# A change to a kernel

A Trainium2 kernel in Tile. Each change is traced through the code before it is run; then its result is given, and at the end why.

## The inputs

From the reference program:

~~~python
D_MODEL = 1024
BATCH = 1
SEQ = 512
DEPTH = 1
GRID_W = 64
CTX_LEN = 256
N_ADA = 9
FFN_HIDDEN = 2816
D_HYENA = 512
HYENA_N_PROJ = 3
SHORT_CONV_W = 3
FILTER_EMB_BANDS = 16
FILTER_EMB_DIM = 1 + 2 * FILTER_EMB_BANDS
FILTER_HIDDEN = 64
FILTER_INNER = 2
FILTER_OUT_SCALE = 0.02 * FILTER_HIDDEN ** -0.5
DECAY_TARGET = 1e-2
FAST_DECAY_PCT = 0.3
SLOW_DECAY_PCT = 1.5
N_DIFF_HEADS = 4
DIFF_HEAD_DIM = 64
D_DIFF = N_DIFF_HEADS * 2 * DIFF_HEAD_DIM
D_MIX = D_HYENA + D_DIFF
D_IN = HYENA_N_PROJ * D_HYENA + 3 * D_DIFF
ROPE_BASE = 10000.0
Q_BLOCK = 128
RMS_EPS = 1e-6
SUBLN_EPS = 1e-5
kernel_name = 'hybrid_hyena_diffattn_dit_layer'
_drawn_inputs = setup_inputs
def setup_inputs(seed: int = 0) -> dict:
    key = jax.random.key(seed)
    ks = jax.random.split(key, 24)
    def nrm(k, shape, s):
        return s * jax.random.normal(k, shape, jnp.float32)
    return {
        'x': nrm(ks[0], (BATCH, SEQ, D_MODEL), 1.0),
        'c': nrm(ks[1], (BATCH, D_MODEL), 1.0),
        'ctx': nrm(ks[2], (BATCH, CTX_LEN, D_MODEL), 1.0),
        'c_ctx': nrm(ks[3], (D_MODEL,), 1.0),
        'ada_w': nrm(ks[4], (DEPTH, D_MODEL, N_ADA * D_MODEL), 0.5 * D_MODEL ** -0.5),
        'ada_b': nrm(ks[5], (DEPTH, N_ADA * D_MODEL), 0.01),
        'norm_g': 1.0 + nrm(ks[6], (DEPTH, 3, D_MODEL), 0.02),
        'ffn_w_gate': nrm(ks[7], (DEPTH, 2, D_MODEL, FFN_HIDDEN), D_MODEL ** -0.5),
        'ffn_w_up': nrm(ks[8], (DEPTH, 2, D_MODEL, FFN_HIDDEN), D_MODEL ** -0.5),
        'ffn_w_down': nrm(ks[9], (DEPTH, 2, FFN_HIDDEN, D_MODEL), FFN_HIDDEN ** -0.5),
        'w_in': nrm(ks[10], (DEPTH, D_MODEL, D_IN), D_MODEL ** -0.5),
        'w_out': nrm(ks[11], (DEPTH, D_MIX, D_MODEL), D_MIX ** -0.5),
        'hyena_conv_w': nrm(ks[12], (DEPTH, SHORT_CONV_W, HYENA_N_PROJ * D_HYENA), SHORT_CONV_W ** -0.5),
        'hyena_conv_b': nrm(ks[13], (DEPTH, HYENA_N_PROJ * D_HYENA), 0.01),
        'filt_w1': nrm(ks[14], (DEPTH, FILTER_EMB_DIM, FILTER_HIDDEN), FILTER_EMB_DIM ** -0.5),
        'filt_b1': nrm(ks[15], (DEPTH, FILTER_HIDDEN), 0.1),
        'filt_w_inner': nrm(ks[16], (DEPTH, FILTER_INNER, FILTER_HIDDEN, FILTER_HIDDEN), FILTER_HIDDEN ** -0.5),
        'filt_b_inner': nrm(ks[17], (DEPTH, FILTER_INNER, FILTER_HIDDEN), 0.1),
        'filt_sin_freq': 1.0 + nrm(ks[18], (DEPTH, FILTER_HIDDEN), 0.02),
        'filt_w_out': nrm(ks[19], (DEPTH, FILTER_HIDDEN, 2 * D_HYENA), FILTER_OUT_SCALE),
        'hyena_bias': nrm(ks[20], (DEPTH, D_HYENA), 1.0),
        'diff_lambda': nrm(ks[21], (DEPTH, 4, DIFF_HEAD_DIM), 0.1),
        'diff_subln_g': 1.0 + nrm(ks[22], (DEPTH, 2 * DIFF_HEAD_DIM), 0.02),
        'final_g': 1.0 + nrm(ks[23], (D_MODEL,), 0.02),
    }
def setup_inputs(seed=0):
    import zlib
    import numpy as np
    out = dict(_drawn_inputs(seed))
    spreads = {}
    factors = {'ada_b': 3.94,
     'norm_g': 5.761,
     'hyena_conv_b': 8.0,
     'filt_w1': 2.822,
     'filt_b1': 8.0,
     'filt_b_inner': 8.0,
     'filt_sin_freq': 8.0,
     'filt_w_out': 2.951,
     'diff_subln_g': 64.0,
     'final_g': 8.087,
     'diff_lambda': 8.0}
    for name, (base, spread) in spreads.items():
        noise = np.random.default_rng([zlib.crc32(name.encode()), seed]).standard_normal(out[name].shape)
        drawn = base * np.exp(spread * noise) if base else spread * noise
        out[name] = __import__('jax').numpy.asarray(drawn.astype(out[name].dtype))
    for name, factor in factors.items():
        out[name] = (out[name] * factor).astype(out[name].dtype)
    return out
~~~

## The kernel

This version passes the check below. Parts that the changes do not touch are left out, as marked.

~~~python
import math
import numpy as np
import concourse.bass as bass
import concourse.tile as tile
from concourse import mybir
from concourse.masks import make_identity
from concourse._compat import with_exitstack
from contextlib import ExitStack
F32 = mybir.dt.float32
F32R = mybir.dt.float32r
AF = mybir.ActivationFunctionType
ALU = mybir.AluOpType
AX = mybir.AxisListType
PSUM = bass.MemoryType.PSUM
P = 128
D = 1024
KT = D // P
TL = 512
TC = 256
TT = TL + TC
# ... lines 21 to 26 stand in the diff
HC = 256
NL = 512
HEADS = 4
# ... lines 30 to 36 stand in the diff
SMALL, ZONE_F = 2049, 7008
START = """
x P P A P x Apv Av Av M P R0g Av Apv R0v M R0v Agpv Bg x R0v R1 Agpv B Ev M Bg B Ap R1g R1 Bv f0 R0 f0 M Av R0
Av f0 R1gv f1 R1v f0 M Bv R0v f0 Agv f1 A A M M f1 R0g R1gv B R1 Agp f1 R0v Av R1v M f0 R1v f1 f1 R0 f1 f0 f0
R1v f1
"""
SIDE = (4, 2)
SCHEDULE = """
Gv Z G G Z G Z Z Z G Z Z Z G Cg I0 Dg I0 I1 T0 T0 I1 S0 Cg Dgv T0 C S0 C Cg C X0 S0 T1 T1 S1g X0 S0 T1 Y0 Q0
Y0 Q0v S1g X1 S1g K0 X1 V0v S1 V0v Y1 V0 Y1 K0 L s00 s00 s01 Q1 w00 s01 s02 w01 Q1g V1 a00 K1 s02 a00 s03 s03
w02 w03 a00 V1 K1 s10 V1 a01 s10 Q2 s11 w10 a01 a01 s11 Q2g K2 s12 w11 s12 s13 a10 K2 a10 a10 s13 w12 w13 s20
Q3g s20 J w20 s21 Q3 K3 a11 H0 a11 s21 w21 a11 K3v s30 s30 s31 H0g s31 a20 a20 w30 H0 a20 s22 H0 s22 w31 a30
s23 a30 s23 n00g n00 w22 w23 H0 n10 a30 H0g n20g n10g n20 H0 n30 s32 s32 n30 s33 a21 n00g n20 n30g a21 n10 s33
H0g w32 W0 W0g a21 W0g W0 W0 W0 W0g W0g w33 H1g H1g H1 a31 N0 N0g H1 N0g n01gv a31 a31 N0 H1g H1g N0 n21 N0
n11 H1 H1g n31 n01 F n21g n11 n31g n31v n01 Fg n11 n21v W1g W1 W1g W1 W1 W1g W1v W1g N1g N1g N1 Fv N1g N1v N1
# ... lines 52 to 61 left out
class Arena:
    def __init__(self, ap, words, zone=0):
        self.parts, self.clock = [(0, words, ap)], 0
        self.words, self.zone = words, zone
        self.free = [(0, words - zone, 0)] + ([(words - zone, words, 0)] if zone else [])
        self.low = words
# ... lines 68 to 75 left out
    def get(self, words, at=None):
        words = (words + 7) // 8 * 8
        small = words < SMALL and self.zone > 0
        best = None
        segs = self.free
        runs = []
        for s, e, t in segs:
            if runs and runs[-1][-1][1] == s:
                runs[-1].append((s, e, t))
            else:
                runs.append([(s, e, t)])
        for run in runs:
            lo, hi = run[0][0], run[-1][1]
            if hi - lo < words:
                continue
            for start in (lo, hi - words):
                t = max(tt for s, e, tt in run if s < start + words and e > start)
                inside = start >= self.words - self.zone and self.zone > 0
                key = (small != inside, hi - lo != words, t)
                if best is None or key < best[0]:
                    best = (key, start)
        if at is not None:
            cover = sum(max(0, min(e, at + words) - max(s, at)) for s, e, _ in segs)
            best = (None, at) if cover == words else None
        if best is None:
            raise MemoryError(f"arena: no {words} words in {segs}")
        a, b = best[1], best[1] + words
        rest = []
        for s, e, t in segs:
            if e <= a or s >= b:
                rest.append((s, e, t))
                continue
            if s < a:
                rest.append((s, a, t))
            if e > b:
                rest.append((b, e, t))
        self.free = sorted(rest)
        self.low = min(self.low, sum(e - s for s, e, _ in self.free))
        return Block(self, a, b)
    def put(self, *blocks):
        for b in blocks:
            ar = b.arena
            ar.clock += 1
            ar.free = sorted(ar.free + [(b.a, b.b, ar.clock)])
# ... lines 120 to 122 left out
    def v(self, *dims):
        n = math.prod(dims)
        assert n <= self.b - self.a
        ap = self.arena.view(self.a, self.a + n)
        if len(dims) == 1:
            return ap
        names = "abcde"[:len(dims)]
        kw = {x: d for x, d in zip(names[1:], dims[1:])}
        return ap.rearrange(f"p ({' '.join(names)}) -> p {' '.join(names)}", **kw)
class Ring:
    def __init__(self, arena, n, words):
        self.blocks = [arena.get(words) for _ in range(n)]
        self.i = 0
    def next(self):
        self.i += 1
        return self.blocks[(self.i - 1) % len(self.blocks)]
@with_exitstack
def dit_layer(ctx: ExitStack, tc: tile.TileContext, a, out):
    nc = tc.nc
    V, S, G, T = nc.vector, nc.scalar, nc.gpsimd, nc.tensor
    const = ctx.enter_context(tc.tile_pool(name="const", bufs=1))
    dram = ctx.enter_context(tc.tile_pool(name="dram", bufs=1, space=bass.MemoryType.DRAM))
    ps = ctx.enter_context(tc.tile_pool(name="ps", bufs=1, space=PSUM))
    def bank2(name):
        return ps.tile([P, 1024], F32, tag="two", name=name, bufs=2)
    def bank1(name):
        return ps.tile([P, 512], F32, tag="one", name=name, bufs=4)
# ... lines 150 to 169 left out
    hg = const.tile([P, 2, 2, KT], F32, name="hg")
    A = Arena(const.tile([P, ARENA_F], F32, name="arena_f"), ARENA_F, ZONE_F)
    R = Arena(const.tile([P, ARENA_R], F32R, name="arena_r"), ARENA_R)
    sL_b, sC_b = A.get(KT * TL), A.get(KT * TC)
    sL, sC = sL_b.v(KT, TL), sC_b.v(KT, TC)
    def s_seg(seg):
        t0, n, st = seg
        return sL[:, :, t0:t0 + n] if st == 0 else sC[:, :, t0 - TL:t0 - TL + n]
    r_raw, r_h, r_l = Ring(A, 2, 2048), Ring(R, 3, 1024), Ring(R, 3, 1024)
# ... lines 179 to 185 left out
    def split(hi, lo, src, eng=V):
        S.copy(hi, src)
        eng.tensor_tensor(out=lo, in0=src, in1=hi.bitcast(F32), op=ALU.subtract)
    def stream(src, width=1024):
        raw = r_raw.next()
        nc.sync.dma_start(raw.v(2 * width), src)
        res = []
        for c in range(2):
            h, l = r_h.next().v(width), r_l.next().v(width)
            split(h, l, raw.v(2, width)[:, c, :], aux["lo"])
            res.append((h, l))
        return res
    def mm3(out_, lh, ll, rh, rl, start, stop):
        T.matmul(out_, lh, rh, start=start, stop=False)
        T.matmul(out_, lh, rl, start=False, stop=False)
        T.matmul(out_, ll, rh, start=False, stop=stop)
    def finish_mods(j, st, src):
        s0 = PC["ada_b"][0] + 8 * j
        V.tensor_tensor(out=mod[:, st, j, :], in0=src, in1=prm[:, s0:s0 + 8], op=ALU.add)
# ... lines 205 to 210 left out
    def first_mods(ring, slots, rows):
        banks = []
        def products():
            for i in range(KT):
                t = bank1(f"ada_a{i}")
                banks.append(t)
                for c in range(2):
# ... lines 218 to 220 left out
                    terms = [(cs4, h), (cs4, l)]
                    if aux["plain"]:
                        terms = [(cs0, w)]
# ... lines 224 to 230 left out
        def places():
            for i in range(KT):
# ... lines 233 to 238 left out
                V.tensor_reduce(out=red, in_=t[:, 256:264].rearrange("p (j h s) -> p j s h", j=2, h=2),
                                axis=AX.X, op=ALU.add)
# ... lines 241 to 248 left out
    def ada_sum(j, st, acc):
        red_b = A.get(KT)
        red = red_b.v(KT)
        for half in range(2):
            pt = bank1(f"ada_ps{j}_{st}{half}")
            for n in range(4):
                T.transpose(pt[:, n * P:(n + 1) * P], acc[:, (4 * half + n) * P:(4 * half + n + 1) * P], ident)
            V.tensor_reduce(out=red[:, 4 * half:4 * half + 4], in_=pt.rearrange("p (n k) -> p n k", k=P),
                            axis=AX.X, op=ALU.add)
        finish_mods(j, st, red)
        A.put(red_b)
    def ada_steps(js):
        ring = Ring(A, 2, D)
        for j in js:
            streams = (0, 1) if j < 5 else (0,)
            acc_b = [A.get(D) for _ in streams]
            for k in range(KT):
                w = ring.next().v(D)
                nc.sync.dma_start(w, a["ada"][j - 2, :, k, :])
                for st in streams:
                    acc, sc = acc_b[st].v(D), cs[:, k, st:st + 1]
                    if k == 0:
                        V.tensor_scalar(out=acc, in0=w, scalar1=sc, scalar2=None, op0=ALU.mult)
                    else:
                        V.scalar_tensor_tensor(out=acc, in0=w, scalar=sc, in1=acc, op0=ALU.mult, op1=ALU.add)
                if k % 2:
                    yield
            for st in streams:
                ada_sum(j, st, acc_b[st].v(D))
            A.put(*acc_b)
            yield
        A.put(*ring.blocks)
    def rinv_of(mean_ps, eps_col, n, tmp=A):
        rb, tb = tmp.get(n), tmp.get(n)
        r, t = rb.v(n), tb.v(n)
        e = eps_t[:, eps_col:eps_col + 1]
        S.activation(r, mean_ps, AF.Abs_reciprocal_sqrt, bias=e)
        V.scalar_tensor_tensor(out=t, in0=mean_ps, scalar=e, in1=r, op0=ALU.add, op1=ALU.mult)
        V.scalar_tensor_tensor(out=t, in0=t, scalar=-0.5, in1=r, op0=ALU.mult, op1=ALU.mult)
        V.scalar_tensor_tensor(out=r, in0=t, scalar=1.5, in1=r, op0=ALU.add, op1=ALU.mult)
        tmp.put(tb)
        return rb
    def rms_sum(seg, n_add=KT, tmp=A, eng=V):
        s, n = s_seg(seg), seg[1]
        acc_b, sq = tmp.get(n), [tmp.get(n) for _ in range(2)]
        S.activation(acc_b.v(n), s[:, 0, :], AF.Square)
        for k in range(1, KT):
            S.activation(sq[k % 2].v(n), s[:, k, :], AF.Square)
            if k < n_add:
                eng.tensor_tensor(out=acc_b.v(n), in0=acc_b.v(n), in1=sq[k % 2].v(n), op=ALU.add)
        return [acc_b] + (sq if n_add == KT else [sq[(KT - 1) % 2], sq[KT % 2]]), n_add
    def rms_rinv(seg, name, blocks, n_add, tmp=A):
        n = seg[1]
        m = bank1(f"ms_{name}")[:, :n]
        left = KT - n_add
# ... lines 304 to 307 left out
    def modulate(seg, nidx, uh, ul, k, y, rb):
        t0, n, st = seg
        sc, sh = gsc[:, st, nidx, k:k + 1], mod[:, st, 3 * nidx, k:k + 1]
        hi, lo = uh[:, k, t0:t0 + n], ul[:, k, t0:t0 + n]
        V.scalar_tensor_tensor(out=y, in0=s_seg(seg)[:, k, :], scalar=sc, in1=rb.v(n), op0=ALU.mult, op1=ALU.mult)
        S.activation(hi, y, AF.Identity, bias=sh)
# ... lines 314 to 318 left out
    def adaln(seg, nidx, u, name):
        n = seg[1]
        sums = rms_sum(seg)
# ... lines 322 to 352 left out
        V.tensor_tensor(out=lo, in0=t[1], in1=e, op=ALU.add)
        V.tensor_tensor(out=hi, in0=e, in1=t[1], op=ALU.subtract)
# ... lines 355 to 384 left out
    def filter_spectrum():
# ... lines 386 to 395 left out
        for half in range(2):
            for lt in range(4):
# ... lines 398 to 402 left out
                for d in range(2):
                    V.tensor_tensor(out=hd[:, d, :], in0=hp[:, d, :], in1=dec, op=ALU.mult)
                if lt == 0:
                    V.memset(hd[0:1, 1, :], 0.0)
                for i, op in enumerate((ALU.add, ALU.subtract)):
                    t = t_r.next().v(HC)
                    aux["ew"].tensor_tensor(out=t, in0=hd[:, 0, :], in1=hd[:, 1, :], op=op)
                    split(s_b[i][0].v(4, HC)[:, lt, :], s_b[i][1].v(4, HC)[:, lt, :], t)
                if half and lt == 3:
                    A.put(flt["h"], flt["w"], *dec_r.blocks, *hd_r.blocks, *t_r.blocks)
                yield
            for ft in range(2):
                t = dft_fwd(fw, lambda par, trig, m: [b.v(4, HC)[:, 2 * par + m, :] for b in s_b[trig]],
                            ft, [bank1(f"dft_k{half}{ft}{i}") for i in range(2)])
                sp_b = sp_r.next()
                sp = sp_b.v(2, 2 * HC)
                combine(t, sp[:, 0, :], sp[:, 1, :])
                nc.gpsimd.dma_start(kspec_d[half, ft], sp_b.v(4, HC))
# ... lines 421 to 457 stand in the diff
                split(ah[:, fi, :], al[:, fi, :], act)
                side(f0 + fi)
            if last:
                A.put(*act_b.blocks)
            def down(i, wh, wl, d, seg):
                t0, n, st = seg
                t = bank1(f"dn{idx}{g}{i}{d}")[:, :n]
                for f in range(nf):
                    mm3(t, wh[:, f, :], wl[:, f, :], ah[:, f, t0:t0 + n], al[:, f, t0:t0 + n], f == 0, f == nf - 1)
# ... lines 467 to 473 stand in the diff
                    wgt = stream(wsrc[dp], nf * P)
                    for d2 in range(2):
                        wh, wl = [w.rearrange("p (f d) -> p f d", f=nf) for w in wgt[d2]]
                        d = 2 * dp + d2
                        for i, seg in enumerate(segs):
                            down(i, wh, wl, d, seg)
                A.put(ah_b, al_b)
            else:
                A.put(*u_b)
                wd_b = [R.get(nf * D, wd_at + i * nf * D) for i in range(2)]
                wdh, wdl = [b.v(4, 2, nf, P) for b in wd_b]
                for dp in range(4):
                    raw = r_raw.next()
                    nc.sync.dma_start(raw.v(2 * nf * P), wsrc[dp])
                    split(wdh[:, dp], wdl[:, dp], raw.v(2, nf, P))
                after = before_last()
                for i, seg in enumerate(tail_segs):
                    for d in range(KT):
                        if i and d == 0:
                            yield
                        down(i, wdh[:, d // 2, d % 2], wdl[:, d // 2, d % 2], d, seg)
                        if i == len(tail_segs) - 1 and d == KT - 1:
                            A.put(ah_b, al_b, *wd_b)
                        if i:
# ... lines 498 to 503 stand in the diff
    split(cs4[:, :, 0:2], cs4[:, :, 2:4], cs)
    S.copy(cs0[:, :, 0:2], cs)
    u_b = [R.get(KT * TT, U_AT + i * KT * TT) for i in range(2)]
    uh, ul = u_b[0].v(KT, TT), u_b[1].v(KT, TT)
    spec = filter_spectrum()
    act_b = Ring(A, 2, TT)
    with tc.tile_pool(name="early", bufs=1) as early:
        E = Arena(early.tile([P, ARENA_R2], F32, name="arena_e"), ARENA_R2)
        ada_ring, rows = Ring(E, 3, 1024), Ring(E, 1, 256)
        spare = r_raw.blocks[1]
        ada_ring.blocks += [Block(A, spare.a + i * 1024, spare.a + (i + 1) * 1024) for i in range(2)]
        y_r = [Ring(E, 2, TL), Ring(E, 2, TC)]
        slots = [(r_h.blocks[2].v(1024), r_l.blocks[2].v(1024)), [b.v(KT * TT)[:, KT * TT - 1024:] for b in u_b]]
        first = {}
# ... lines 518 to 521 left out
            nc.sync.dma_start(sC, a["ctxT"])
            yield
        def first_norm(i):
            seg = (SEG_L, SEG_C)[i]
            sums = rms_sum(seg, tmp=E, eng=aux["ew"])
            yield
            rb = rms_rinv(seg, f"a{i}", *sums, tmp=E)
            yield
            for k in range(KT):
                y = y_r[i].next().v(seg[1])
# ... lines 532 to 538 stand in the diff
            for k in range(KT):
                for m in range(2):
                    if m not in first:
                        first[m] = bank2(f"gu0{m}")
                    wh, wl = first["w"][m]
                    mm3(first[m][:, t0:t0 + n], wh[:, k, :], wl[:, k, :], uh[:, k, t0:t0 + n], ul[:, k, t0:t0 + n],
                        k == 0, k == KT - 1)
                yield
        prods, places = first_mods(ada_ring, slots, rows)
        parts = {"x": load_x(), "A": prods, "M": places, "P": filter_mlp(), "R0": first_norm(0), "R1": first_norm(1),
                 "E": first_weights(), "f0": first_tile(0), "f1": first_tile(1), "B": spec}
        for word in START.split():
            take(parts, word)
        for name, g in parts.items():
            assert name == "B" or next(g, 0) == 0, name
    R.extend(ctx.enter_context(tc.tile_pool(name="late", bufs=1)).tile([P, ARENA_R2], F32R, name="arena_r2"),
# ... lines 555 to 582 stand in the diff
            mm3(pp, h[:, k, :], l[:, k, :], uh[:, k, t0:t0 + n], ul[:, k, t0:t0 + n], k == 0, k == KT - 1)
    yhy_d = dram.tile([4, P, TL], F32, name="yhy_d")
    def hy_tile(i, wgt, dst):
        t = bank1(f"hy_ps{i}")
        proj(t, wgt[0], wgt[1], 0, TL)
        w0 = PC["conv_w"][0]
        S.activation(dst, t, AF.Identity, scale=prm[:, w0 + 12 + i:w0 + 13 + i], bias=pc("conv_b", i))
        V.scalar_tensor_tensor(out=dst[:, 1:], in0=t[:, :TL - 1], scalar=prm[:, w0 + i:w0 + i + 1],
                               in1=dst[:, 1:], op0=ALU.mult, op1=ALU.add)
        V.scalar_tensor_tensor(out=dst[:, :TL - 1], in0=t[:, 1:], scalar=prm[:, w0 + 24 + i:w0 + 25 + i],
                               in1=dst[:, :TL - 1], op0=ALU.mult, op1=ALU.add)
    dft_b = {}
    def dft_load():
        for n, at in (("e", A_AT), ("o", A_AT + 4096), ("t", A_AT + 6144)):
            dft_b[n] = [R.get(1024, at), R.get(1024, at + 1024)]
        raw = r_raw.next()
        nc.sync.dma_start(raw.v(2048), a["dft"][0])
        for i, n in enumerate("eo"):
# ... lines 601 to 607 left out
    def hy_in(half):
# ... lines 609 to 611 left out
        for c2 in range(2):
            ct = 2 * half + c2
            x_b = [A.get(TL) for _ in range(2)]
            wgt = stream(a["win"][ct])
# ... lines 616 to 643 left out
    def hy_spec(half):
# ... lines 645 to 647 left out
        for ft in range(2):
# ... lines 649 to 654 left out
            t_b = A.get(4 * HC)
# ... lines 656 to 668 left out
    def hy_x0(half):
        wgt = stream(a["win"][4 + half])
# ... lines 671 to 714 left out
        V.tensor_tensor(out=x, in0=t, in1=rope[:, 0, :], op=ALU.mult)
        V.stream_shuffle(sw, raw, mask)
        aux["ew"].tensor_tensor(out=sw, in0=sw, in1=rope[:, 1, :], op=ALU.mult)
        V.tensor_tensor(out=x, in0=x, in1=sw, op=ALU.add)
        A.put(raw_b, sw_b)
    def qk(hd):
# ... lines 721 to 723 left out
        wgt = stream(a["win"][6 + hd])
# ... lines 725 to 737 left out
    def values(c):
# ... lines 739 to 741 left out
        wgt = [[w.rearrange("p (k f) -> p k f", k=4) for w in x] for x in res]
        for t2 in range(3):
            t = bank1(f"v_ps{c}{t2}").rearrange("p (a f) -> p a f", a=2)
            for tt in range(2 * t2, 2 * t2 + 2):
                for k in range(KT):
                    wh, wl = wgt[k // 4]
# ... lines 748 to 772 left out
        V.tensor_tensor(out=lp, in0=lam_in[:, :, 0, :], in1=lam_in[:, :, 1, :], op=ALU.mult)
        V.tensor_reduce(out=l8[:, 0:2], in_=lp, axis=AX.X, op=ALU.add)
        S.activation(l8[:, 2:4], l8[:, 0:2], AF.Exp)
        late["nlam"] = l8[:, 4:5]
        V.scalar_tensor_tensor(out=late["nlam"], in0=l8[:, 3:4], scalar=-LAM_INIT, in1=l8[:, 2:3],
                               op0=ALU.add, op1=ALU.subtract)
# ... lines 779 to 782 left out
    pr, zs = {}, {}
    def scores(hd, qt):
        z = zs[hd, qt] = late["z"].next().v(8)
        pr[hd, qt] = []
        for s in range(2):
            b = stk[hd][s].v(2048)
            qs, kh, kl = b[:, qt * P:(qt + 1) * P], b[:, TL:TL + TT], b[:, TL + TT:]
# ... lines 790 to 808 left out
        V.tensor_tensor(out=z[:, 3:4], in0=z[:, 3:4], in1=late["nlam"], op=ALU.mult)
# ... lines 810 to 816 left out
    def attend(hd, half):
# ... lines 818 to 820 left out
        for g in range(3):
# ... lines 822 to 828 left out
            ah, al = b.v(2, 512)[:, 0, :], b.v(2, 512)[:, 1, :]
# ... lines 830 to 850 left out
        T.matmul(m, ones_e, sq, start=True, stop=True)
# ... lines 852 to 854 left out
        V.tensor_tensor(out=sq, in0=rb.v(256), in1=o, op=ALU.mult)
# ... lines 856 to 859 left out
    def wo_evac(t, d, seg):
        dst = s_seg(seg)[:, d, :]
        V.scalar_tensor_tensor(out=dst, in0=t, scalar=mod[:, 0, 5, d:d + 1], in1=dst, op0=ALU.mult, op1=ALU.add)
# ... lines 863 to 872 left out
    def wo(group, half):
        seg = (SEG_A, SEG_B)[half]
# ... lines 875 to 878 left out
        for rw in range(2):
            res = stream(a["wout"][group, rw])
            for c, wgt in enumerate(res):
                wh, wl = [w.rearrange("p (d k f) -> p d k f", d=2, k=4) for w in wgt]
                for d2 in range(2):
                    d = 4 * rw + 2 * c + d2
                    t = bank1(f"wo{group}{half}{d}")[:, :256]
                    for k in range(4):
                        mm3(t, wh[:, d2, k, :], wl[:, d2, k, :], yh[:, k, :], yl[:, k, :], k == 0, k == 3)
                    wo_evac(t, d, seg)
                    if d == KT - 1 and group:
                        A.put(*yat[half])
                    elif d == KT - 1:
                        late["users"] -= 1
                        if not late["users"]:
                            A.put(*late["yhy"])
                    yield
    def norm2(half):
        if not half:
            late["u"] = [R.get(KT * TL, U_AT + i * KT * TL) for i in range(2)]
        yield from adaln((SEG_A, SEG_B)[half], 2, lambda: [b.v(KT, TL) for b in late["u"]], f"c{half}")
    def first_tiles():
        late["act"] = A.get(N_FIRST * TL)
        vh, vl = [b.v(KT, TL) for b in late["u"]]
# ... lines 903 to 909 stand in the diff
                    for k in range(KT):
                        mm3(t[:, m, :], wh[:, k, :], wl[:, k, :], vh[:, k, t0:t0 + n], vl[:, k, t0:t0 + n],
                            k == 0, k == KT - 1)
                yield
                S.activation(act, t[:, 0, :], AF.Silu)
                V.tensor_tensor(out=act, in0=t[:, 1, :], in1=act, op=ALU.mult)
                yield
    def norm_c():
        for i, _ in enumerate(adaln(SEG_C, 1, lambda: (uh, ul), "b1")):
# ... lines 919 to 921 left out
    parts = {"Z": rest, "G": adaln(SEG_L, 1, lambda: (uh, ul), "b0"), "D": dft_load(), "C": norm_c(), "L": lam_prep(), "J": yhy_load(), "F": first_tiles()}
    for i in range(2):
        parts.update({f"I{i}": hy_in(i), f"T{i}": hy_fwd(i), f"S{i}": hy_spec(i), f"X{i}": hy_x0(i),
                      f"Y{i}": hy_out(i), f"V{i}": values(i), f"H{i}": wo(0, i), f"W{i}": wo(1, i), f"N{i}": norm2(i)})
    for h in range(HEADS):
        parts.update({f"Q{h}": qk(h), f"K{h}": stack_qk(h)})
        for q in range(4):
            parts.update({f"s{h}{q}": scores(h, q), f"w{h}{q}": weights(h, q)})
        for i in range(2):
            parts.update({f"a{h}{i}": attend(h, i), f"n{h}{i}": head_norm(h, i)})
    words = SCHEDULE.split()
    last_u, last_q, last_w, last_a = (max(i for i, w in enumerate(words) if w[0] in ws) for ws in ("IXQV", "Q", "w", "a"))
    for i, word in enumerate(words):
        take(parts, word)
        if i == last_u:
            A.put(*u_b)
        if i == last_q:
            A.put(late["rope"])
        if i == last_w:
            A.put(*late["p"][1].blocks, *late["z"].blocks, late["lam"])
        if i == last_a:
            A.put(*late["p"][0].blocks, *late["a"])
    for name, g in parts.items():
        if name != "F":
            assert next(g, 0) == 0, name
    u_b = late["u"]
    uh, ul = u_b[0].v(KT, TL), u_b[1].v(KT, TL)
    def before1():
        def after(i):
            seg = (SEG_A, SEG_B)[i]
            n = seg[1]
            s = s_seg(seg)
            sums = rms_sum(seg, KT - i)
            yb = A.get(KT * n)
            y = yb.v(KT, n)
            for k in range(KT):
                if k % 4 == 1:
                    S.activation(y[:, k, :], s[:, k, :], AF.Copy, scale=pc("fg", k))
            rb = rms_rinv(seg, f"f{i}", *sums)
            for k in range(KT):
                if k % 4 == 1:
                    G.tensor_tensor(out=y[:, k, :], in0=y[:, k, :], in1=rb.v(n), op=ALU.mult)
                else:
                    V.scalar_tensor_tensor(out=y[:, k, :], in0=s[:, k, :], scalar=pc("fg", k), in1=rb.v(n),
                                           op0=ALU.mult, op1=ALU.mult)
                if k % 4 == 3:
                    nc.sync.dma_start(out[i, k // 4], y[:, k - 3:k + 1, :])
# ... lines 969 to 975 stand in the diff
def _shape_constants():
    f32 = np.float32
    perm = np.concatenate([np.arange(0, NL, 2), np.arange(1, NL, 2)])
    t = np.linspace(0.0, 1.0, NL, dtype=f32)[:, None]
    omega = (f32(2.0 * math.pi / NL) * np.arange(NL, dtype=f32))[:, None]
    bands = np.linspace(1e-4, 15, 16, dtype=f32)[None, :]
    ang = (omega * bands).astype(f32)
    emb = np.concatenate([t, np.cos(ang.astype(np.float64)), -np.sin(ang.astype(np.float64))], axis=-1).astype(f32)
    embT = np.zeros((P, NL // 2), f32)
    embT[:33], embT[64:97] = np.split(emb[perm].T, 2, axis=1)
    deltas = np.abs(np.linspace(math.log(1e-2) / 1.5, math.log(1e-2) / 0.3, DH, dtype=f32))
    decay = np.exp((-t * deltas).astype(np.float64)).astype(f32)
    dec = decay[perm].reshape(4, P, 2, HC).transpose(2, 0, 1, 3) / f32(512.0)
    i = np.arange(256)
    mats = []
    for par in range(2):
        th = 2 * math.pi * (np.outer(2 * i + par, 2 * i + 1) % 2048) / 2048.0
        mats.append(np.stack([np.cos(th), np.sin(th)], axis=1))
# ... lines 994 to 1000 left out
    for p in range(P):
        d = p % 64
        ax, half, j = d // 32, (d % 32) // 16, d % 16
        th = ((rows if ax == 0 else cols) * inv[j]).astype(f32).astype(np.float64)
# ... lines 1005 to 1008 left out
def _layout(i):
    f = {k: np.asarray(v) for k, v in i.items()}
    prm = np.zeros((P, NPC), np.float32)
    def put(name, v):
        prm[:v.shape[0], PC[name][0]:PC[name][1]] = v
# ... lines 1014 to 1016 left out
    put("g", _cols(f["norm_g"][0].reshape(-1)))
    put("conv_w", _cols(f["hyena_conv_w"][0].reshape(-1)))
    put("conv_b", _cols(f["hyena_conv_b"][0]))
    put("hbias", _cols(f["hyena_bias"][0]))
    put("subg", _cols(f["diff_subln_g"][0]))
    put("fg", _cols(f["final_g"]))
    put("fb", np.tile(np.concatenate([f["filt_b1"][0][:, None], f["filt_b_inner"][0].T], axis=1), (2, 1)))
    put("freq", np.tile(f["filt_sin_freq"][0][:, None], (2, 1)))
    put("lam", np.broadcast_to(f["diff_lambda"][0].reshape(1, 256), (P, 256)))
    w = {}
    w["prm"] = prm
    w["xT"] = f["x"][0].T.reshape(KT, P, TL).transpose(1, 0, 2)
    w["ctxT"] = f["ctx"][0].T.reshape(KT, P, TC).transpose(1, 0, 2)
# ... lines 1030 to 1043 stand in the diff
    w["wv"] = f["w_in"][0][:, 2560:].reshape(KT, P, 2, 256).transpose(2, 1, 0, 3).reshape(2, P, 2048)
    w["wout"] = (f["w_out"][0].reshape(2, 4, P, 2, 4, P).transpose(0, 3, 2, 4, 1, 5).reshape(2, 2, P, 2048))
    fw = np.zeros((64, 3, 64), np.float32)
    fw[:33, 0], fw[:, 1:] = f["filt_w1"][0], f["filt_w_inner"][0].transpose(1, 0, 2)
    w["filt_w"] = np.zeros((P, 3, P), np.float32)
    w["filt_w"][:64, :, :64] = w["filt_w"][64:, :, 64:] = fw
    w["filt_wo"] = f["filt_w_out"][0].reshape(64, 2, 2, HC).transpose(0, 2, 1, 3).reshape(64, 2 * DH)
    w.update(_shape_constants())
    return {k: np.ascontiguousarray(v) for k, v in w.items()}
# ... lines 1053 to 1059 stand in the diff
        args[name] = nc.dram_tensor(f"in_{name}", x.shape, F32, kind="ExternalInput").ap()
    o = nc.dram_tensor("out_T", (2, 2, P, 4, 256), F32, kind="ExternalOutput").ap()
    with tile.TileContext(nc) as tc:
        dit_layer(tc, args, o)
    r = run_bass_kernel_spmd(nc, [arrays], core_ids=[0])
    y = r.results[0]["out_T"]
    return np.ascontiguousarray(y.transpose(0, 4, 1, 3, 2).reshape(1, TL, D))
~~~

## The check

Each version is built for the chip and then run in the instruction-level simulator with its race detector on. The run must end, and the outputs must be finite and agree with the reference within bounds. A version can fail by a data race, a semaphore race, a deadlock, NaN or inf, wrong values, a read of memory that it has not written, or a refusal by the build. The simulator fills memory that was never written with NaN and refuses most reads of bytes that still belong to an earlier tile. Tile gives a tile its slot at its first write; tiles of one tag take their slots in the order in which the code first writes them, while other ready work may be reordered; a deadlock over slots is found when the kernel is built.

## Change 1, to the kernel above

~~~diff
--- before.py
+++ after.py
@@ -21,6 +21,8 @@
 FF = 2816
 NFT = FF // P
 GROUPS = (5, 6, 7, 4)
+GROUPS1 = (4, 2, 4, 4, 4, 4)
+HT = TT // 2
 ADA = range(2, 9)
 N_FIRST = 2
 DH = 512
@@ -30,7 +32,7 @@
 EPS = 1e-6
 SUB_EPS = 1e-5
 LAM_INIT = 0.8 - 0.6 * math.exp(0.0)
-ARENA_R, ARENA_R2, ARENA_F = 26624, 8192, 17248
+ARENA_R, ARENA_R2, ARENA_F = 28672, 8192, 18496
 GAP = 64
 R2_AT = ARENA_R + GAP
 U_AT, A_AT = 6144, 18432
@@ -421,37 +423,30 @@
                 if half and ft:
                     A.put(*sp_r.blocks, *s_b[0], *s_b[1], *m_b[0], *m_b[1])
                 yield
-    def ffn(idx, n_tok, segs, tail_segs, u_b, uh, ul, places, wd_at, side, before_last, pre=None, first=None, act_b=None):
-        two = n_tok > 512
-        act_b = act_b or Ring(A, 2, n_tok)
+    def ffn(idx, n_tok, segs, tail_segs, u_b, uh, ul, places, wd_at, side, before_last, first):
+        act_b = Ring(A, 2, n_tok)
         f0 = 0
         for g, nf in enumerate(GROUPS):
             last = g == len(GROUPS) - 1
             ah_b, al_b = [R.get(nf * n_tok, x) for x in places(g, nf)]
             ah, al = ah_b.v(nf, n_tok), al_b.v(nf, n_tok)
             for fi in range(nf):
-                if first and f0 + fi < N_FIRST:
+                if f0 + fi < N_FIRST:
                     for _ in first:
                         pass
                     split(ah[:, fi, :], al[:, fi, :], late["act"].v(N_FIRST, n_tok)[:, fi, :])
                     if fi == N_FIRST - 1:
                         A.put(late["act"])
                     continue
-                if pre and f0 + fi == 0:
-                    pg, pu = [t[:, :n_tok] for t in pre]
-                else:
-                    wgt = stream(a["wgu"][idx, f0 + fi])
-                    if two:
-                        pg, pu = bank2(f"g{idx}{g}{fi}")[:, :n_tok], bank2(f"u{idx}{g}{fi}")[:, :n_tok]
-                    else:
-                        t = bank2(f"gu{idx}{g}{fi}")
-                        pg, pu = t[:, 0:n_tok], t[:, 512:512 + n_tok]
-                    for m, pp in enumerate((pg, pu)):
-                        wh, wl = [w.rearrange("p (k f) -> p k f", k=KT) for w in wgt[m]]
-                        for t0, n, _ in segs:
-                            for k in range(KT):
-                                mm3(pp[:, t0:t0 + n], wh[:, k, :], wl[:, k, :],
-                                    uh[:, k, t0:t0 + n], ul[:, k, t0:t0 + n], k == 0, k == KT - 1)
+                wgt = stream(a["wgu"][f0 + fi])
+                t = bank2(f"gu{idx}{g}{fi}")
+                pg, pu = t[:, 0:n_tok], t[:, 512:512 + n_tok]
+                for m, pp in enumerate((pg, pu)):
+                    wh, wl = [w.rearrange("p (k f) -> p k f", k=KT) for w in wgt[m]]
+                    for t0, n, _ in segs:
+                        for k in range(KT):
+                            mm3(pp[:, t0:t0 + n], wh[:, k, :], wl[:, k, :],
+                                uh[:, k, t0:t0 + n], ul[:, k, t0:t0 + n], k == 0, k == KT - 1)
                 act = act_b.next().v(n_tok)
                 S.activation(act, pg, AF.Silu)
                 V.tensor_tensor(out=act, in0=pu, in1=act, op=ALU.mult)
@@ -467,7 +462,7 @@
                 dst = s_seg(seg)[:, d, :]
                 V.scalar_tensor_tensor(out=dst, in0=t, scalar=hg[:, st, idx, d:d + 1], in1=dst,
                                        op0=ALU.mult, op1=ALU.add)
-            wsrc = [a["wd"][idx, (f0 * P * D + dp * nf * P * 256):(f0 * P * D + (dp + 1) * nf * P * 256)]
+            wsrc = [a["wd"][(f0 * P * D + dp * nf * P * 256):(f0 * P * D + (dp + 1) * nf * P * 256)]
                     .rearrange("(p x) -> p x", p=P) for dp in range(4)]
             if not last:
                 for dp in range(4):
@@ -498,6 +493,229 @@
                             yield
                     after(i)
             f0 += nf
+    def macaron1(u_b, uh, ul, pre, act_b, side, steps):
+        NP0 = GROUPS1[0]
+        x_b = [R.get(1024, A_AT + 12 * 2 * HT), R.get(1024, R2_AT + 6144), R.get(1024, R2_AT + 7168)]
+        slots = [(b.v(2, 512)[:, 0, :], b.v(2, 512)[:, 1, :]) for b in r_h.blocks + r_l.blocks + x_b]
+        NS = len(slots)
+        ab = R.get(2 * 4 * TT, R2_AT)
+        acts = {}
+        def act_views(nf):
+            return [ab.v(2, 4, TT)[:, i, 0:nf, :] for i in range(2)]
+        acts[0] = act_views(NP0)
+        ah, al = acts[0]
+        for f in range(NP0):
+            if f == 0:
+                pg, pu = [t[:, :TT] for t in pre]
+            else:
+                wgt = stream(a["wgu0"][f])
+                pg, pu = bank2(f"g0{f}")[:, :TT], bank2(f"u0{f}")[:, :TT]
+                for m, pp in enumerate((pg, pu)):
+                    wh, wl = [w.rearrange("p (k f) -> p k f", k=KT) for w in wgt[m]]
+                    for t0, n, _ in (SEG_L, SEG_C):
+                        for k in range(KT):
+                            mm3(pp[:, t0:t0 + n], wh[:, k, :], wl[:, k, :],
+                                uh[:, k, t0:t0 + n], ul[:, k, t0:t0 + n], k == 0, k == KT - 1)
+            act = act_b.next().v(TT)
+            S.activation(act, pg, AF.Silu)
+            V.tensor_tensor(out=act, in0=pu, in1=act, op=ALU.mult)
+            split(ah[:, f, :], al[:, f, :], act)
+            side(f)
+        t_b = [[R.get(4 * HT, A_AT + (2 * i + j) * 4 * HT) for j in range(2)] for i in range(3)]
+        def blk(kh, th):
+            return [w[:, 4 * kh:4 * kh + 4, HT * th:HT * th + HT] for w in (uh, ul)]
+        b11, b12, b21, b22 = blk(0, 0), blk(0, 1), blk(1, 0), blk(1, 1)
+        t1, t2, t3 = [[b.v(4, HT) for b in x] for x in t_b]
+        t4 = b12
+        def token_sums():
+            z_ = A.get(2 * HT)
+            x, y, z = [b.v(2, HT) for b in act_b.blocks + [z_]]
+            def sub(eng, o, p, q, op=ALU.subtract):
+                p, q = [w.bitcast(F32) if w.dtype == F32R else w for w in (p, q)]
+                eng.tensor_tensor(out=o, in0=p, in1=q, op=op)
+            for q in range(2):
+                c = slice(2 * q, 2 * q + 2)
+                p11, p12, p21, p22 = [[w[:, c, :] for w in b] for b in (b11, b12, b21, b22)]
+                sub(G, z, p12[1], p11[1])
+                sub(V, x, p12[0], p11[0])
+                sub(G, y, p22[0], p12[0])
+                sub(V, x, x, z, ALU.add)
+                split(t1[0][:, c, :], t1[1][:, c, :], x)
+                yield
+                sub(G, z, p22[1], p12[1])
+                sub(V, x, p22[0], x)
+                sub(V, x, x, p22[1], ALU.add)
+                split(t2[0][:, c, :], t2[1][:, c, :], x)
+                yield
+                sub(V, y, y, z, ALU.add)
+                split(t3[0][:, c, :], t3[1][:, c, :], y)
+                if q:
+                    A.put(z_)
+                yield
+                sub(V, x, p21[0], x)
+                sub(V, x, x, p21[1], ALU.add)
+                split(t4[0][:, c, :], t4[1][:, c, :], x)
+                yield
+        units, order = [], []
+        f0, done = 0, 0
+        for g, nf in enumerate(GROUPS1):
+            last = g == len(GROUPS1) - 1
+            if g:
+                for pr in range(nf // 2):
+                    for m in range(2):
+                        units.append(a["wgu1"][(f0 - NP0) // 2 + pr, m])
+                        order += [("p", (g, pr, m, j), len(units) - 1) for j in range(7)]
+            n_d = min(KT, 2048 // (nf * P))
+            for d in range(KT):
+                if d % n_d == 0:
+                    at = f0 * P * D + d * nf * P * P
+                    units.append(a["wd1"][at:at + n_d * nf * P * P].rearrange("(p x) -> p x", p=P))
+                order.append(("d", (g, nf, d, d % n_d), len(units) - 1))
+            f0 += nf
+        raws = {}
+        def load(u):
+            if u < len(units):
+                raws[u] = r_raw.next()
+                nc.sync.dma_start(raws[u].v(2048)[:, :units[u].shape[1]], units[u])
+        s_r = [A.get(512) for _ in range(2)]
+        sv = [b.v(512) for b in s_r]
+        def source(i):
+            kind, arg, u = order[i]
+            if kind == "d":
+                g, nf, d, dd = arg
+                return raws[u].v(2048)[:, dd * nf * P:(dd + 1) * nf * P], []
+            a11, a12, a21, a22 = [raws[u].v(4, 512)[:, k, :] for k in range(4)]
+            j = arg[3]
+            src = (a11, sv[1], a21, sv[0], a12, a22, sv[1])[j]
+            sums = {1: [(sv[0], a21, a22, ALU.add), (sv[1], sv[0], a11, ALU.subtract)],
+                    2: [(a21, a11, a21, ALU.subtract)], 6: [(sv[1], a12, sv[1], ALU.subtract)]}.get(j, [])
+            return src, sums
+        def sums_of(i):
+            if i < len(order):
+                for o, p, q, op in source(i)[1]:
+                    V.tensor_tensor(out=o, in0=p, in1=q, op=op)
+        def cast(i):
+            u = order[i][2]
+            if i == 0 or order[i - 1][2] != u:
+                load(u + 1)
+            src = source(i)[0]
+            S.copy(slots[i % NS][0][:, :src.shape[1]], src)
+        def low(i):
+            src = source(i)[0]
+            h, l = [w[:, :src.shape[1]] for w in slots[i % NS]]
+            V.tensor_tensor(out=l, in0=src, in1=h.bitcast(F32), op=ALU.subtract)
+        st = {}
+        def product(g, pr, m, j, slot):
+            if j == 0:
+                st["ab"], st["cd"] = bank2(f"ab{g}{pr}{m}"), bank2(f"cd{g}{pr}{m}")
+            at = (0, 1, 2, 3, 0, 2, 3)[j]
+            o = st["cd" if at > 1 else "ab"][:, 512 * (at % 2):512 * (at % 2) + HT]
+            bh, bl = (b11, t2, t3, t1, b21, t4, b22)[j]
+            wh, wl = [w.rearrange("p (k f) -> p k f", k=4) for w in slot]
+            for k in range(4):
+                terms = ((wh, bh), (wh, bl), (wl, bh))
+                for n, (w, b) in enumerate(terms):
+                    T.matmul(o, w[:, k, :], b[:, k, :], start=j < 4 and k + n == 0, stop=k == 3 and n == 2,
+                             skip_group_check=True)
+        def after_product(g, pr, m, j):
+            pa, pb = [st["ab"][:, 512 * i:512 * i + HT] for i in range(2)]
+            pc_, pd = [st["cd"][:, 512 * i:512 * i + HT] for i in range(2)]
+            act = [b.v(2, HT) for b in act_b.blocks]
+            ah, al = acts[g]
+            def out(i, t, src=None):
+                o = act[i][:, t, :]
+                if m == 0:
+                    S.activation(o, o if src is None else src, AF.Silu)
+                else:
+                    V.tensor_tensor(out=o, in0=src, in1=o, op=ALU.mult)
+            def add(i, t, p, q):
+                if m == 0:
+                    V.tensor_tensor(out=act[i][:, t, :], in0=p, in1=q, op=ALU.add)
+                    out(i, t)
+                else:
+                    w = st["w_r"].next().v(HT)
+                    V.tensor_tensor(out=w, in0=p, in1=q, op=ALU.add)
+                    out(i, t, w)
+            if "u_r" not in st:
+                st["u_r"], st["w_r"] = Ring(A, 2, HT), Ring(A, 2, HT)
+            u_r, w_r = st["u_r"], st["w_r"]
+            if j == 0:
+                st["u"] = u_r.next().v(HT)
+                S.copy(st["u"], pa)
+            elif j == 1:
+                V.tensor_tensor(out=st["u"], in0=pb, in1=st["u"], op=ALU.add)
+            elif j == 2:
+                st["w"] = act[1][:, 1, :] if m == 0 else w_r.next().v(HT)
+                V.tensor_tensor(out=st["w"], in0=pc_, in1=st["u"], op=ALU.add)
+            elif j == 3:
+                V.tensor_tensor(out=st["w"], in0=pd, in1=st["w"], op=ALU.add)
+                out(1, 1, st["w"])
+            elif j == 4:
+                out(0, 0, pa)
+            elif j == 5:
+                add(1, 0, pc_, st["u"])
+                if m:
+                    split(ah[:, 2 * pr + 1, :], al[:, 2 * pr + 1, :], act_b.blocks[1].v(TT))
+            else:
+                add(0, 1, pd, st["u"])
+                if m:
+                    split(ah[:, 2 * pr, :], al[:, 2 * pr, :], act_b.blocks[0].v(TT))
+        def down(g, nf, d, slot, seg):
+            t0, n, strm = seg
+            t = bank1(f"dn0{g}{d}{strm}")[:, :n]
+            ah, al = acts[g]
+            wh, wl = [w[:, :nf * P].rearrange("p (f d) -> p f d", f=nf) for w in slot]
+            fs = [f for i in range(nf // 2) for f in (2 * i + 1, 2 * i)]
+            for f in fs:
+                mm3(t, wh[:, f, :], wl[:, f, :], ah[:, f, t0:t0 + n], al[:, f, t0:t0 + n], f == fs[0], f == fs[-1])
+            return t
+        def after_down(t, d, seg):
+            dst = s_seg(seg)[:, d, :]
+            V.scalar_tensor_tensor(out=dst, in0=t, scalar=hg[:, seg[2], 0, d:d + 1], in1=dst, op0=ALU.mult, op1=ALU.add)
+        LA = NS - 1
+        load(0)
+        for i in range(LA):
+            sums_of(i)
+            cast(i)
+            low(i)
+        sums = token_sums()
+        pending, n = None, len(order)
+        for i, (kind, arg, u) in enumerate(order):
+            last = kind == "d" and arg[0] == len(GROUPS1) - 1
+            slot = slots[i % NS]
+            if kind == "p":
+                if arg[3] == 0:
+                    acts[arg[0]] = act_views(GROUPS1[arg[0]])
+                product(*arg, slot)
+                post = lambda arg=arg: after_product(*arg)
+            else:
+                g, nf, d, _ = arg
+                ts = [(down(g, nf, d, slot, seg), d, seg) for seg in ((SEG_L,) if last else (SEG_L, SEG_C))]
+                post = lambda ts=ts: [after_down(*x) for x in ts]
+            ahead = i + LA
+            if ahead < n:
+                cast(ahead)
+                sums_of(ahead + 1)
+            if pending:
+                pending()
+            if ahead < n:
+                low(ahead)
+            pending = post
+            if kind == "d" and arg[0] == 0:
+                next(sums, None)
+            elif kind == "d" and not last:
+                next(steps, None)
+        pending()
+        assert next(sums, 0) == 0 and next(steps, 0) == 0
+        A.put(*st["u_r"].blocks, *st["w_r"].blocks, *s_r, *act_b.blocks)
+        R.put(*u_b, *[b for x in t_b for b in x])
+        yield
+        for i in range(n - KT, n):
+            g, nf, d, _ = order[i][1]
+            after_down(down(g, nf, d, slots[i % NS], SEG_C), d, SEG_C)
+            if d == KT - 1:
+                R.put(ab, *x_b)
+            yield
     SEG_L, SEG_C = (0, TL, 0), (TL, TC, 1)
     SEG_A, SEG_B = (0, TL // 2, 0), (TL // 2, TL // 2, 0)
     S.activation(cs.rearrange("p k s -> p s k"), pc("c", 0, 16).rearrange("p (s k) -> p s k", s=2), AF.Silu)
@@ -532,7 +750,7 @@
                 modulate(seg, 0, uh, ul, k, y, rb)
                 yield
         def first_weights():
-            first["w"] = [[w.rearrange("p (k f) -> p k f", k=KT) for w in x] for x in stream(a["wgu"][0, 0])]
+            first["w"] = [[w.rearrange("p (k f) -> p k f", k=KT) for w in x] for x in stream(a["wgu0"][0])]
             yield
         def first_tile(i):
             t0, n, _ = (SEG_L, SEG_C)[i]
@@ -555,28 +773,17 @@
              R2_AT, ARENA_R2)
     steps = ada_steps(ADA)
     def side(f):
-        if f < len(SIDE):
-            for _ in range(SIDE[f]):
-                next(spec)
+        for _ in range(SIDE[f] if f < len(SIDE) else 0):
+            next(spec)
         if f == len(SIDE) - 1:
             assert next(spec, 0) == 0
-        elif f >= len(SIDE):
-            next(steps, None)
-            next(steps, None)
-    u1 = {}
-    def before0():
-        for _ in steps:
-            pass
-        u1["b"] = [R.get(KT * TT, U_AT + i * KT * TT) for i in range(2)]
-        u1["h"], u1["l"] = [b.v(KT, TT) for b in u1["b"]]
-        return lambda i: None
-    def places0(g, nf):
-        first, last = g == 0, g == len(GROUPS) - 1
-        return (R2_AT if first else A_AT), (R2_AT if first else A_AT) + nf * TT if first or last else R2_AT
-    rest = ffn(0, TT, [SEG_L, SEG_C], [SEG_L, SEG_C], u_b, uh, ul, places0, R2_AT, side, before0,
-               pre=[first[m] for m in range(2)], act_b=act_b)
+        if f:
+            next(steps)
+            next(steps)
+    rest = macaron1(u_b, uh, ul, [first[m] for m in range(2)], act_b, side, steps)
     next(rest)
-    u_b, uh, ul = u1["b"], u1["h"], u1["l"]
+    u_b = [R.get(KT * TT, U_AT + i * KT * TT) for i in range(2)]
+    uh, ul = u_b[0].v(KT, TT), u_b[1].v(KT, TT)
     def proj(pp, h, l, t0, n):
         h, l = [w.rearrange("p (k f) -> p k f", k=KT) for w in (h, l)]
         for k in range(KT):
@@ -903,7 +1110,7 @@
         for t0, n, _ in (SEG_A, SEG_B):
             for f in range(N_FIRST):
                 act = late["act"].v(N_FIRST, TL)[:, f, t0:t0 + n]
-                wgt = stream(a["wgu"][1, f])
+                wgt = stream(a["wgu"][f])
                 t = bank1(f"gu1_{f}{t0}").rearrange("p (m t) -> p m t", m=2)
                 for m in range(2):
                     wh, wl = [w.rearrange("p (k f) -> p k f", k=KT) for w in wgt[m]]
@@ -969,7 +1176,7 @@
             A.put(rb, yb)
         return after
     for _ in ffn(1, TL, [SEG_L], [SEG_A, SEG_B], u_b, uh, ul,
-        lambda g, nf: (A_AT, A_AT + nf * TL), R2_AT, lambda f: None, before1, first=parts["F"]):
+                 lambda g, nf: (A_AT, A_AT + nf * TL), R2_AT, lambda f: None, before1, parts["F"]):
         pass
 def _cols(v):
     return np.ascontiguousarray(np.asarray(v, np.float32).reshape(-1, P).T)
@@ -1030,14 +1237,18 @@
     w["ada"] = f["ada_w"][0].reshape(KT, P, 9, D)[:, :, 2:].transpose(2, 1, 0, 3)
     w["ada01"] = f["ada_w"][0].reshape(2, 4, P, 9, KT, P)[:, :, :, :2].transpose(4, 0, 2, 1, 3, 5).reshape(2 * KT, P, 1024)
     gu = np.stack([f["ffn_w_gate"][0], f["ffn_w_up"][0]], axis=1)
-    w["wgu"] = gu.reshape(2, 2, KT, P, NFT, P).transpose(0, 4, 3, 1, 2, 5).reshape(2, NFT, P, 2048)
-    wd = f["ffn_w_down"][0]
-    parts, f0 = [], 0
-    for nf in GROUPS:
-        x = wd[:, f0 * P:(f0 + nf) * P].reshape(2, nf, P, 4, 2, P).transpose(0, 3, 2, 4, 1, 5)
-        parts.append(x.reshape(2, -1))
-        f0 += nf
-    w["wd"] = np.concatenate(parts, axis=1)
+    plain = gu.reshape(2, 2, KT, P, NFT, P).transpose(0, 4, 3, 1, 2, 5).reshape(2, NFT, P, 2048)
+    w["wgu0"], w["wgu"] = plain[0, :GROUPS1[0]], plain[1]
+    w["wgu1"] = (gu[0].reshape(2, KT, P, NFT, P)[:, :, :, GROUPS1[0]:].reshape(2, KT, P, -1, 2, P)
+                 .transpose(3, 0, 2, 4, 1, 5).reshape(-1, 2, P, 2048))
+    for name, wd, groups in (("wd1", f["ffn_w_down"][0, 0], GROUPS1), ("wd", f["ffn_w_down"][0, 1], GROUPS)):
+        parts, f0 = [], 0
+        for nf in groups:
+            n_d = 2 if name == "wd" else min(KT, 2048 // (nf * P))
+            x = wd[f0 * P:(f0 + nf) * P].reshape(nf, P, KT // n_d, n_d, P).transpose(2, 1, 3, 0, 4)
+            parts.append(x.reshape(-1))
+            f0 += nf
+        w[name] = np.concatenate(parts)
     win = f["w_in"][0][:, :2560].reshape(KT, P, 20, P).transpose(2, 1, 0, 3)
     order = [(4 + i, 8 + i) for i in range(4)] + [(0, 1), (2, 3)] + [(12 + i, 16 + i) for i in range(4)]
     w["win"] = np.stack([np.concatenate([win[i].reshape(P, 1024), win[j].reshape(P, 1024)], axis=1) for i, j in order])
@@ -1053,7 +1264,7 @@
 def kernel(**inputs):
     import concourse.bacc as bacc
     from concourse.bass_utils import run_bass_kernel_spmd
-    nc = bacc.Bacc("TRN2", target_bir_lowering=False, num_devices=1)
+    nc = bacc.Bacc("TRN2", target_bir_lowering=False, num_devices=1, dynamic_dma_scratch_size=2048)
     arrays, args = {}, {}
     for name, x in _layout(inputs).items():
         arrays[f"in_{name}"] = x
~~~

### Trace

1. The diff, hunk by hunk.
- `GROUPS1 = (4, 2, 4, 4, 4, 4)` and `HT` = 384 are new.
- `ARENA_R` goes to 28672 and `ARENA_F` to 18496 words.
- `ffn` loses its `pre`/`two` branches and the layer index of `wgu`/`wd`.
- `macaron1` is new: slots in R, `ab` at `R2_AT`, seven-product block multiplication, PSUM tags "two" and "one", and a deferred call `pending`.
- `first_weights` changes a weight name, and `first_tiles` drops the layer index.
- `side` steps `spec` and `steps`; `rest` becomes `macaron1`.
- `_layout` builds `wgu0`, `wgu`, `wgu1`, `wd1`, `wd`.
- The DMA scratch is set to 2048.

2. Does SBUF still hold it? The arenas go from 52064 to 55360 words, so 13184 bytes are added per partition. The SBUF page of the Trainium skill puts the descriptor scratch at 16 KiB; 16384 - 2048 frees 14336 bytes. Growth is less than what is freed. Whether 2048 is enough for `kspec_d`'s DMA on GpSimd is not shown.

3. Do the blocks of R fit? The rings take 0..6144 and `u_b` takes 6144..18432. `t_b` is six blocks of 1536 from 18432 to 27648, and `x_b[0]` is 27648..28672, which is `ARENA_R`. `ab` takes 6144 from `R2_AT`, then two of 1024, together 8192. `x_b[0]` is taken while `spec` may still hold blocks; its `get` lines are left out, so this stays open. `t_b` comes after `side(1)` asserts that `spec` has ended.

4. Do layouts and indices agree? `wgu1` per partition is (s, kt, c), so quarters of 512 are a11, a12 (s=0) and a21, a22 (s=1), as `source` unpacks them. 18 tiles give 9 pairs; `(f0 - NP0) // 2 + pr` starts at 0. For `wd1`, nf=4 gives `n_d`=4 and nf=2 gives 8; both widths are 2048. `at` advances by nf\*P\*P per d, matching the (group, p, d, f, c) order. `wd` keeps n_d=2, the old order.

5. Is the algebra right? S1=a21+a22, S2=S1-a11, S3=a11-a21, S4=a12-S2; T1=b12-b11, T2=b22-T1, T3=b22-b12, and t4=b21-T2. Then c11=P1+a12·b21, U2=P1+S2T2, c22=U2+S3T3+S1T1, c21=U2+S3T3+a22t4, c12=U2+S1T1+S4b22. `at = (0,1,2,3,0,2,3)[j]` and `after_product` produce exactly these, provided that each j reads its own banks. Banks `ab` and `cd` are two each; every result has its own bank. `start=j < 4 and k + n == 0` clears one bank only, so j=4, 5, 6 accumulate onto kept bits.

6. Do the weight sums overwrite something still needed? `sums_of(ahead + 1)` precedes `low(ahead)`. For ahead at j=0, source a11 and writes sv0, sv1; at j=1, source sv1 and write a21; at j=5, source a22 and write sv1. None collides. `load(u + 1)` reuses the buffer of u-1 after its last `low` was written in an earlier trip, so Tile sees the order.

7. Do the generators end? `token_sums` yields 8 times and group 0 has 8 d trips; the final `next(sums, 0)` ends it. `steps` has 7·5=35 yields; 6 in `side` plus 32 in groups 1 to 4 is 38. Both asserts hold.

8. Which tile does the deferred evacuation read? Each trip does the product first, then `if pending: pending()` for the previous trip, and `pending = post` last. `post` binds `arg`, but `after_product` fetches its banks when called: `pc_, pd = [st["cd"][...] ...]`. Meanwhile `product` at `j == 0` executes `st["ab"], st["cd"] = bank2(...), bank2(...)`.
 Trips: i=0..7 are the downs of group 0; i=8..14 are (1,0,0,j=0..6); i=15 is (1,0,1,0).
 At i=9, pending j=0 reads `ab` of m=0, unchanged.
 At i=14, pending j=5 reads `cd` of m=0, unchanged.
 At i=15, `product(1,0,1,0)` first replaces both entries by `ab101` and `cd101` and writes `ab101` columns 0..383. Then pending runs `after_product(1,0,0,6)`: `add(0, 1, pd, st["u"])` takes `pd` from `cd101`, columns 512..895.
 Nothing has written `cd101` at this point; its bank 1 gets its first matmul at i=18 (j=3). The needed values sit in `cd100`.

9. Could anything make step 8 harmless? The lambda captures only `arg`, and no copy of the tiles is kept. The slot for tag "two" has two buffers, so `cd101` can only land where an earlier tile lay, most likely `cd100`'s place. Even then the bytes belong to the earlier tile, and the check refuses such a read. The fault recurs at each m=0 to m=1 change and at each new pair within a group.

10. The same deferral at the change from products to downs: for group 1, the trip after (1,0,1,6) is d=0. `down` issues its matmuls on `ah[:, 0, ...]` before `pending()` runs `split(ah[:, 2 * pr, :], ...)` for pair 0. The order `fs` = 1, 0 puts the late block last inside the sum, but program order still has the read first. Those matmuls read group 0's activations in block 0, so d=0 of each later group would be wrong in value. This comes after i=15. Group 0 itself is clean, since its splits all precede the loop.

11. Other accesses. `token_sums` reads `uh`/`ul` as F32 on V and G in SBUF only, legal for both. It writes t4 over b12 after the t1 and t3 reads of the same slice. `down` in the tail uses slots of the last 8 orders; NS=9, and nothing casts past n, so they remain.

12. Weighing. The read in step 8 is reached in every schedule, at the first change of m in group 1, and concerns a PSUM tile without a prior write. The stale activations of step 10 would give wrong values but come later. A refusal or deadlock while Tile places the unwritten `cd101` is possible, since its first access is a read; the unseen `spec` placement is a lesser build risk. The forecast is a refused read of memory never written or still owned by an earlier tile.

Verdict before the run: it reads memory that it has not written, or goes out of bounds (chance of passing: 4 in 100).

### Result

The version read memory that it had not written, or went out of bounds.

~~~text
RuntimeError: Attempt to read data for psum tensor cd101_1550 (id: 61) accessed memory that's potentially conflicting with
  - cd100_1437 (line 149, id: 59)
~~~

## Trying a fix

Step 8 found it: `cd101_1550` (id 61) is the unwritten tile read for `pd`; `cd100_1437` (id 59, line 149) holds the wanted sums. Each deferred call needs its own tiles bound. Step 10's late split must likewise precede `down` at d=0.

~~~diff
--- before.py
+++ after.py
@@ -618,7 +618,7 @@
                     T.matmul(o, w[:, k, :], b[:, k, :], start=j < 4 and k + n == 0, stop=k == 3 and n == 2,
                              skip_group_check=True)
-        def after_product(g, pr, m, j):
-            pa, pb = [st["ab"][:, 512 * i:512 * i + HT] for i in range(2)]
-            pc_, pd = [st["cd"][:, 512 * i:512 * i + HT] for i in range(2)]
+        def after_product(g, pr, m, j, t_ab, t_cd):
+            pa, pb = [t_ab[:, 512 * i:512 * i + HT] for i in range(2)]
+            pc_, pd = [t_cd[:, 512 * i:512 * i + HT] for i in range(2)]
             act = [b.v(2, HT) for b in act_b.blocks]
             ah, al = acts[g]
@@ -688,7 +688,10 @@
                     acts[arg[0]] = act_views(GROUPS1[arg[0]])
                 product(*arg, slot)
-                post = lambda arg=arg: after_product(*arg)
+                post = lambda arg=arg, t_ab=st["ab"], t_cd=st["cd"]: after_product(*arg, t_ab, t_cd)
             else:
                 g, nf, d, _ = arg
+                if pending and d == 0:
+                    pending()
+                    pending = None
                 ts = [(down(g, nf, d, slot, seg), d, seg) for seg in ((SEG_L,) if last else (SEG_L, SEG_C))]
                 post = lambda ts=ts: [after_down(*x) for x in ts]
~~~

The deferred j=6 call now reads `cd100`, while `ab101` can take the slot of `ab100`, whose last read is issued two trips earlier; `cd101` is first written at j=2, after the deferred read. The last split of each group precedes its first down product, so no stale activations remain. No arena request moves and two buffers suffice. What remains is a hidden fault in left-out lines or in the arithmetic. Chance of passing: 85 in 100.

The patched version passed the check.

The run confirms both mends together, in the simulator only; the patched version was not run on a chip. The patch cures the fault: each deferred call reads the tiles that its product wrote. It keeps the deferral except at `d == 0` of groups 1 to 5, where the pending evacuation is now issued before `down` and `cast`. No run tested that hunk alone, so no run shows step 10's wrong values.

## Why change 1 failed

The rule, from the check's text, is that most reads of bytes still belonging to an earlier tile are refused, this one among them. Before the change nothing could break it here: `ffn` evacuated `pg` and `pu` right after their matmuls, under local names that were rebound only after those reads, and it issued every `split` of a group before the first `down`.

On a chip this read would meet the bytes of `cd100`. Whether anything orders it after the j=6 matmuls is not printed, so harm from it is unclear (not run). The trace's second fault, the first `down` of a group ahead of the last `split`, is wrong by program order anywhere (not run).

The trace in hindsight. Step 8 decided it, and step 9 foresaw the slot conflict.

Recounted, and holding: 35 yields against 6 + 32 = 38 calls; i=8..14 for the first seven products and i=15 for the next; columns 512..895; 13184 bytes added against 14336 freed; nine slots for eight tail orders.

Two doubts rested on what is not printed: the 2048 scratch in step 2, and `x_b[0]` beside the blocks of `spec` in step 3. The patched version keeps both and passes, so both hold under the check. Step 10 holds by the printed order of the code, though no run isolates it.

To carry over. When a change defers an evacuation past the next product, check that the deferred closure reads the PSUM tile its own product wrote: it binds the tile itself, or it runs before the next product rebinds the dictionary entry it looks up. Also check that the deferred call runs before the first consumer of its output.
